# A change to a kernel

A Trainium2 kernel in raw Bass. Each change is traced through the code before it is run; then its result is given, and at the end why.

## The inputs

From the reference program:

~~~python
D_MODEL = 1024
BATCH = 1
SEQ = 512
DEPTH = 2
CHUNK = 64
N_MIXERS = 2
N_CONV_LAYERS = (DEPTH + 1) // 2
N_SSD_LAYERS = DEPTH // 2
N_MOD = 6
EPS = 1e-6
SC_WIDTH = 3
M_EXPAND = 2
M_D_INNER = M_EXPAND * D_MODEL
M_HEAD_DIM = 64
M_N_HEADS = M_D_INNER // M_HEAD_DIM
M_N_GROUPS = 8
M_HEADS_PER_GROUP = M_N_HEADS // M_N_GROUPS
M_D_STATE = 128
M_CONV_WIDTH = 4
M_CONV_DIM = M_D_INNER + 2 * M_N_GROUPS * M_D_STATE
M_IN_DIM = M_D_INNER + M_CONV_DIM + M_N_HEADS
SSD_CHUNK = CHUNK
D_FF = -(-8 * D_MODEL // (3 * 256)) * 256
DEPTH_2 = 1
ATTN_HEAD_DIM = 64
ATTN_WIDTH = D_MODEL // 2
ATTN_HEADS = ATTN_WIDTH // ATTN_HEAD_DIM
LEFT_CHUNKS = 8
BAND = (LEFT_CHUNKS + 1) * CHUNK
REL_CLIP = 128
N_REL = 2 * REL_CLIP + 1
DN_HEAD_DIM = 128
DN_WIDTH = D_MODEL - ATTN_WIDTH
DN_HEADS = DN_WIDTH // DN_HEAD_DIM
CONV_WIDTH = 4
MIX_WIDTH = ATTN_WIDTH + DN_WIDTH
IN_PROJ_WIDTH = 3 * ATTN_WIDTH + 4 * DN_WIDTH + 2 * DN_HEADS
PEER_HEADS = 8
PEER_KEY_DIM = 256
N_KEYS = 128
def setup_inputs(seed=0):
    out = dict(first_inputs(seed))
    for name, value in second_inputs(seed + 1).items():
        if name != "x":
            out[name + "_2"] = value
    return out
def setup_inputs(seed=0):
    import zlib
    import numpy as np
    out = dict(_drawn_inputs(seed))
    spreads = {}
    factors = {'m_conv_b': 5.794,
     'm_d': 3.007,
     'm_norm_g': 21.043,
     'norm1_gain_2': 8.0,
     'attn_q_gain_2': 8.0,
     'attn_k_gain_2': 8.0,
     'attn_out_gain_2': 64.0,
     'dn_a_log_2': 3.987,
     'dn_dt_bias_2': 3.005,
     'dn_out_gain_2': 22.99,
     'norm2_gain_2': 42.302,
     'peer_query_gain_2': 41.256,
     'attn_rel_bias_2': 5.626}
    for name, (base, spread) in spreads.items():
        noise = np.random.default_rng([zlib.crc32(name.encode()), seed]).standard_normal(out[name].shape)
        drawn = base * np.exp(spread * noise) if base else spread * noise
        out[name] = jnp.asarray(drawn.astype(out[name].dtype))
    for name, factor in factors.items():
        out[name] = (out[name] * factor).astype(out[name].dtype)
    return out
~~~

## The kernel

This version passes the check below. Parts that the changes do not touch are left out, as marked.

~~~python
from contextlib import ExitStack
import concourse.bass as bass
from concourse import mybir
ALU = mybir.AluOpType
ACT = mybir.ActivationFunctionType
F32 = mybir.dt.float32
F32R = mybir.dt.float32r
U32 = mybir.dt.uint32
AX_X = mybir.AxisListType.X
D = 1024
S = 512
FF = 2816
KF = 22
EPS = 1e-6
# ... lines 15 to 28 left out
CIDENT, CTRI, CTRIS, CBLK, CONES, CGT = 0, 1, 2, 3, 4, 5
# ... lines 30 to 36 left out
    def tick(self, key):
        self.n += 1
        self.value[key] = self.n
        return self.sem, 1
    def at(self, key):
        return self.sem, self.value.get(key, 0)
# ... lines 43 to 48 left out
    def tick(self, key, slot=0):
        self.n[slot] += 16
        self.value[key] = (self.sems[slot], self.n[slot])
        return self.sems[slot], 16
    def at(self, key):
        return self.value.get(key, (self.sems[0], 0))
class Ring:
    def __init__(self, items, book):
        self.items, self.no, self.keys = items, {}, []
        book.append(self)
    def begin(self):
        self.keys = []
    def claim(self, key):
        self.no[key] = len(self.keys)
        self.keys.append(key)
        return self.items[self.no[key] % len(self.items)]
# ... lines 65 to 76 left out
    def claim(self, key, banks):
        i = self.turn.get(banks, 0)
        self.turn[banks] = i + 1
        b = banks[i % len(banks)]
        self.where[key] = (b, self.n[b])
        self.n[b] += 1
        return self.aps[b]
    def __getitem__(self, key):
        return self.aps[self.where.get(key, (0, 0))[0]]
    def vacant(self, key):
        b, n = self.where[key]
        return self.sems[b], n
    def release(self, key):
        return self.sems[self.where.get(key, (0, 0))[0]], 1
    def done(self, key):
        b, n = self.where.get(key, (0, -1))
        return self.sems[b], n + 1
class Unissued:
    def then_inc(self, sem, value):
        return self
class Engine:
    def __init__(self, e):
        self.e, self.known = e, {}
    def wait_ge(self, sem, value):
        if value > self.known.get(sem.name, 0):
            self.known[sem.name] = value
            if self.e is not None:
                self.e.wait_ge(sem, value)
    def mm(self, o, a, b, start=True, stop=True, skip=False):
        if self.e is None:
            return Unissued()
        return self.e.matmul(o, a, b, start=start, stop=stop, skip_group_check=skip)
# ... lines 109 to 112 left out
    def act(self, o, a, func, bias=0.0, scale=1.0, accum=None):
        if self.e is None:
            return Unissued()
        if accum is None:
            return self.e.activation(o, a, func, bias=bias, scale=scale)
        return self.e.activation(o, a, func, bias=bias, scale=scale, accum_out=accum)
# ... lines 119 to 122 left out
    def ts(self, o, a, s1, op0, s2=None, op1=None):
        if self.e is None:
            return Unissued()
        if op1 is None:
            return self.e.tensor_scalar(o, a, s1, None, op0)
        return self.e.tensor_scalar(o, a, s1, s2, op0, op1)
# ... lines 129 to 161 left out
def build(nc, t, out):
    ctx = ExitStack()
    with ctx:
        book = []
        new_sem = lambda name: ctx.enter_context(nc.semaphore(name))
        signal = lambda name: Signal(new_sem(name), book)
# ... lines 168 to 170 left out
        psum = ctx.enter_context(nc.psum_tensor("psum", [128, 8, 512], F32))
# ... lines 172 to 176 left out
        at = [0]
# ... lines 178 to 215 left out
        def cc(name, i=0, n=1):
            a = COL[name] + i
            return col[:, a:a + n]
# ... lines 219 to 222 left out
        ones = const[:, CONES, :]
        gt_ = const[:, CGT, :]
        ps = Psum([psum[:, i, :] for i in range(8)], [new_sem(f"bank{i}_free") for i in range(8)], book)
        ga = Psum(tmp[3:6], [new_sem(f"ga{i}_free") for i in range(3)], book)
        sq = Psum(tmp[0:3], [new_sem(f"sq{i}_free") for i in range(3)], book)
# ... lines 228 to 230 left out
        PIECES, pc = [], {}
        def piece(name, src, k=8):
            pc[name] = len(PIECES)
            PIECES.append((src, k))
        def out_pieces(half, src, groups):
            for kk in range(8):
                for k0, nk in groups:
                    piece(("out", half, kk, k0), src[kk, :, k0 * 128:(k0 + nk) * 128], nk)
        FGROUPS, MGROUPS, GROUP = [(0, 8), (8, 8), (16, 6)], [(0, 8), (8, 8)], [(0, 8)]
        for kk in range(8):
            for part in range(3):
                piece(("conv", kk, part), t["ain"][8 * part + kk])
        out_pieces(0, t["aout"], GROUP)
        for kk in range(KF):
            for part in range(2):
                piece(("ffn", 1, kk, part), t["fin"][0, 2 * kk + part])
        out_pieces(1, t["fout"], FGROUPS)
        piece("dt", t["mdt"])
        for n in range(32):
            piece(("xbc", n), t["mxbc"][n])
        for kk in range(16):
            piece(("z", kk), t["mz"][kk])
# ... lines 253 to 260 left out
        for f in range(2):
            for what, kk in HALF:
                if f == 0:
                    SPLIT.append(len(PIECES))
                piece(("half", f, what, kk), t["fout2"][kk] if what == "out" else t["fin"][1, 2 * kk + (what == "up")])
            for n in range(12):
                piece(("qkv", f, n), t["win2"][n])
            piece(("ba", f), t["win2ba"])
            for n in range(12):
                piece(("dn", f, n), t["win2"][12 + n])
            for m in range(4):
# ... lines 272 to 279 stand in the diff
        due, credit = 16, 0.0
        for p in range(NP):
            if p >= 2 and due < 144:
                credit += 1.0 if p < 34 else 0.5
                while credit >= 1 and due < 144:
                    LOADS.append(("ada", due))
                    if due % 4 == 3:
                        FIN.setdefault(p, []).append(due // 4)
# ... lines 288 to 295 left out
        w_hi, w_lo, gemm = signal("w_hi"), signal("w_lo"), signal("gemm")
        ada_step, ada_mm, mod_ok = signal("ada_step"), signal("ada_mm"), signal("mod_ok")
        col_in, const_in, x_in = landed("col_landed"), landed("const_landed"), landed("x_landed")
        csil_ok = signal("csil")
# ... lines 300 to 305 left out
        def sp_load(e, i):
            kind, n = LOADS[i]
            s = slot_of(i)
            if former(i) >= 0:
                old, m = LOADS[former(i)]
                if old == "w":
                    e.wait_ge(*(w_lo.at(m) if m in SPLIT_NO else gemm.at(m)))
# ... lines 313 to 321 left out
        def act_ahead(e):
# ... lines 323 to 329 left out
            if q >= 3:
                e.wait_ge(*gemm.at(SPLIT[q - 3]))
            e.act(w_tile(p)[1], raw[slot_of(NUMBER["w", p])][:, 0:n], ACT.Copy).then_inc(*w_hi.tick(p))
# ... lines 333 to 348 left out
        def dve_ada(e, n, src):
# ... lines 350 to 356 left out
            for i in range(2):
                ck = csil[:, c0 + 2 * p + i:c0 + 2 * p + i + 1]
                w = src[:, 512 * i:512 * i + 512]
                if p == 0 and i == 0:
                    e.ts(acc, w, ck, ALU.mult).then_inc(*ada_step.tick((n, 0)))
                else:
                    e.wait_ge(*ada_step.at((n, 0) if i else n - 1))
                    e.stt(acc, w, ck, acc, ALU.mult, ALU.add).then_inc(*ada_step.tick(n if i else (n, 0)))
# ... lines 365 to 372 left out
        def dve_fin(e, j):
# ... lines 374 to 376 left out
            e.tt(mod[:, o:o + 4], ps["mod", j][:, 0:4], bias, ALU.add).then_inc(*ps.release(("mod", j)))
        def pe_gemm(e, p, o, rhs, k0=0, start=True, stop=True, ready=None, own=None):
# ... lines 379 to 381 left out
            for i in range(k) if own is None else own:
# ... lines 383 to 388 left out
                if i == k - 1:
                    ins.then_inc(*gemm.tick(p))
# ... lines 391 to 397 left out
        sq_ok, ln_ok, rs_ok, dve_b, h_hi, h_lo, x_ok, der_ok = [
# ... lines 399 to 425 left out
        def act_square(e, key, src):
            b = sq.claim(key, (0, 1, 2))
            e.wait_ge(*sq.vacant(key))
            e.act(b, src, ACT.Square).then_inc(*sq_ok.tick(key))
        def pe_stat(e, key, o, mat, start, stop):
            e.wait_ge(*const_in.at(0))
            e.wait_ge(*sq_ok.at(key))
            e.mm(o, mat, sq[key], start, stop).then_inc(*sq.release(key))
        def act_rstd(e, name, last, n, r, width=512):
            e.wait_ge(*sq.done(last))
            e.act(r, ps[name][:, 0:width], ACT.Ln, bias=cc("eps"), scale=1.0 / n).then_inc(*ps.release(name))
            e.wait_ge(*ps.done(name))
            e.act(r, r, ACT.Exp, scale=-0.5).then_inc(*rs_ok.tick(name))
# ... lines 439 to 457 left out
        def dve_pre(e, i):
            if i:
                dve_ahead(e)
            for k in range(10):
# ... lines 462 to 470 left out
                if k > 1:
                    m = k - 2
                    e.wait_ge(*h_hi.at((i, m)))
                    e.stt(hlr[:, m, :], h_b(m), shift(i, m), hhf[:, m, :], ALU.add, ALU.subtract).then_inc(
# ... lines 475 to 487 left out
        def pe_out(e, i, groups, rhs, ready, norm=True, behind_first=None):
# ... lines 489 to 500 left out
            if norm:
                e.wait_ge(*sq.done(("post", i, 6)))
                e.mm(stat, ones, ysum, True, False)
                pe_stat(e, ("post", i, 7), stat, ones, False, True)
        def act_out(e, i, groups, made=0):
            for kk in range(8):
                for k0, nk in groups[0 if kk else made:]:
                    act_ahead(e)
                e.wait_ge(*gemm.at(pc["out", i, kk, groups[-1][0]]))
                if kk:
                    act_square(e, ("post", i, kk), ps["y", i, kk])
                else:
                    e.act(ysum, ps["y", i, kk], ACT.Square).then_inc(*sq_ok.tick(("post", i, kk)))
# ... lines 514 to 517 left out
        def act_y(e, i, kk):
            e.wait_ge(*der_ok.at((i, "post")))
            e.act(yT[:, kk, :], ps["y", i, kk], ACT.Copy, scale=post(i, kk)).then_inc(*ps.release(("y", i, kk)))
        def dve_out(e, i, groups, made=0):
# ... lines 522 to 528 left out
            for k in range(9):
# ... lines 530 to 532 left out
                if k:
                    e.wait_ge(*y_sc.at((i, k - 1)))
                    e.tt(xT[:, k - 1, :], xT[:, k - 1, :], yT[:, k - 1, :], ALU.add).then_inc(*x_ok.tick((i, k - 1)))
        def pool_out(e, i):
            for kk in range(1, 7):
                key = "post", i, kk
                e.wait_ge(*sq_ok.at(key))
                if kk > 1:
                    e.wait_ge(*sq.done(("post", i, kk - 1)))
                e.tt(ysum, ysum, sq[key], ALU.add).then_inc(*sq.release(key))
        at[0] = BASE
# ... lines 544 to 595 left out
        at[0] = BASE
# ... lines 597 to 636 left out
        at[0] = BASE
# ... lines 638 to 684 left out
            def done(ins):
                step[0] += 1
                ins.then_inc(*sig.tick((tag, "soft", step[0])))
                e.wait_ge(*sig.at((tag, "soft", step[0])))
# ... lines 689 to 812 left out
        def dve_ssd_a(e, n):
# ... lines 814 to 825 left out
            e.ts(segb[p], segb[p], 0.0, ALU.min).then_inc(*s_min.tick(n))
# ... lines 827 to 834 left out
        def act_ssd_a(e, n):
# ... lines 836 to 840 left out
            e.act(ceb[p], ps[k2], ACT.Exp).then_inc(*ps.release(k2))
            e.wait_ge(*s_min.at(n))
            e.act(segb[p], segb[p], ACT.Exp).then_inc(*s_exp.tick(n))
# ... lines 844 to 846 left out
            e.act(btk[p], ps[k1][:, 128:256], ACT.Copy).then_inc(*ps.release(k1))
# ... lines 848 to 889 left out
        def dve_ssd_b(e, n):
            g, c = ITS[n]
            kept = st[g % 2]
            if c == 3:
                e.wait_ge(*s_y.at(n))
                for u in range(2):
                    kk = 2 * g + u
                    e.stt(xs[:, kk, :], xs[:, kk, :], cc("md", kk), ps["sy", g, u], ALU.mult, ALU.add).then_inc(
                        *ps.release(("sy", g, u)))
            elif c:
# ... lines 900 to 904 left out
                e.tt(kept, ps["ss", g, c][:, 0:256], kept, ALU.add).then_inc(*ps.release(("ss", g, c)))
        def act_ssd_b(e, n):
            g, c = ITS[n]
            if c == 0:
                e.wait_ge(*s_st.at(n))
                e.act(st[g % 2], ps["ss", g, 0][:, 0:256], ACT.Copy).then_inc(*ps.release(("ss", g, 0)))
        def pe_norm_pair(e, g, banks):
            o = ps.claim(("zn", g), banks)
            e.wait_ge(*ps.vacant(("zn", g)))
            e.wait_ge(*sq.done(("zn", g, 0)))
            pe_stat(e, ("zn", g, 1), o, ones, True, True)
        def pool_pair_sum(e, g):
            e.wait_ge(*sq_ok.at(("zn", g, 1)))
            e.tt(sq["zn", g, 1], sq["zn", g, 1], sq["zn", g, 0], ALU.add).then_inc(*sq.release(("zn", g, 0)))
# ... lines 919 to 922 left out
        def dve_apply(e, kk):
            g = kk // 2
            e.wait_ge(*rs_ok.at(("zn", g)))
            e.stt(xs[:, kk, :], xs[:, kk, :], cc("mng", kk), rst[g % 2], ALU.mult, ALU.mult).then_inc(*n_ok.tick(kk))
# ... lines 927 to 932 left out
        def act_z(e, kk):
            b = ga.claim(("z", kk), (0, 1, 2))
            e.wait_ge(*ga.vacant(("z", kk)))
            e.wait_ge(*gemm.at(pc["z", kk]))
# ... lines 937 to 986 left out
        def act_pair_log(e, g):
            e.wait_ge(*sq.done(("zn", g, 1)))
            e.act(rst[g % 2], ps["zn", g], ACT.Ln, bias=cc("eps"), scale=1.0 / 256).then_inc(*ps.release(("zn", g)))
        def act_pair_root(e, g):
            e.wait_ge(*ps.done(("zn", g)))
            e.act(rst[g % 2], rst[g % 2], ACT.Exp, scale=-0.5).then_inc(*rs_ok.tick(("zn", g)))
# ... lines 993 to 1021 left out
        at[0] = hi_at
        o_f, o_r = [tiles(a, 16) for a in take_r(8192)]
        ol_r = tiles(take_r(8192, xs_at)[1], 16)
        def act_o(e, tiles_of):
            for kk in tiles_of:
# ... lines 1027 to 1029 left out
                e.act(o_r[:, kk, :], xs[:, kk, :], ACT.Copy).then_inc(*o_hi.tick(kk))
# ... lines 1031 to 1036 left out
        part = [slice(128 * j, 128 * j + 128) for j in range(4)]
# ... lines 1038 to 1049 left out
        H = tiles(room(2048), 8)
# ... lines 1051 to 1060 left out
        keys = tiles(room(256), 2)
        iota, qrs = room(16), room(32)
# ... lines 1063 to 1084 left out
        SB = [ring_mem[5], ring_mem[6], over[:, 2048:4096], over[:, 0:2048]]
        nine = lambda a: [a[:, 512 * i:512 * i + 512] for i in range(9)]
        spare_set = [kv_mem[:, 512 * i:512 * i + 512] for i in range(8)] + [merge(H[:, 4:6, :])]
# ... lines 1088 to 1095 left out
        HB, AVB, ATB, QGB, SCB, QSB = (2, 3, 4, 5, 6, 7), (2,), (3, 4), (4, 5, 6), (2, 3), (7,)
        PJB = ((0, 1, 5, 6, 7), (5, 6, 7))
        rel_in, lvl_in, key_in = landed("rel_landed"), landed("levels_landed"), landed("keys_landed", 2)
        t_h, q_ok, rel_ok, keys_ok = [
            signal(n) for n in ("h_tail", "qk_normed", "rel_masked", "keys_scaled")]
        s_ok, s_max, s_e, s_nrm, s_t, av_ok, aog_ok = [
            signal(n) for n in ("scores", "score_max", "probs", "probs_normed", "probs_turned", "att_values",
                                "att_normed")]
        ba_act, ba_dve, ba_pe = signal("ba_act"), signal("ba_dve"), signal("ba_pe")
# ... lines 1105 to 1111 stand in the diff
        a_hi, hy_ok = signal("half_gated"), signal("half_out")
        g_dot, g_gelu, g_act, g_diag, g_mm = [
            signal(n) for n in ("dots", "gelu", "gated", "diag", "expert_added")]
        def par(*programs):
            live = list(programs)
            while live:
                live = [g for g in live if next(g, True) is None]
                if live:
                    yield
        def wait_steps(n):
            for _ in range(n):
                yield
# ... lines 1124 to 1126 left out
        def pe_plain(e, p, o, rhs, ready=None):
            w = raw[slot_of(NUMBER["w", p])]
            e.wait_ge(*w_in.at(("w", p)))
            for k in range(8):
                if ready is not None:
                    e.wait_ge(*ready(k))
                ins = e.mm(o, w[:, part[0]] if k == 0 else w[:, 128 * k:128 * k + 128], rhs(k), k == 0, k == 7)
            ins.then_inc(*gemm.tick(p))
        def pe_pair_stat(e, key, o, mat, start, stop):
            e.wait_ge(*sq_ok.at(key))
            e.mm(o, mat, sq[key][:, 0:256], start, False)
            e.mm(o, mat, sq[key][:, 256:512], False, stop).then_inc(*sq.release(key))
        hrows = lambda k: H[:, k, :]
# ... lines 1140 to 1145 left out
        def pe_norm(e, i, f, banks):
# ... lines 1147 to 1150 left out
            for s in range(7):
                for m in ((0, 1), (2,), (3,))[s] if s < 3 else ():
                    pe_pair_stat(e, ("tn", i, f, m), o[:, 0:256], ones, m == 0, m == 3)
                yield
        def act_norm(e, i, f):
            for s in range(8):
                for m in ((0, 1), (2,), (3,))[s] if s < 3 else ():
                    e.wait_ge(*x_half(i, f, 2 * m + 1))
                    b = sq.claim(("tn", i, f, m), (0, 1, 2))
                    e.wait_ge(*sq.vacant(("tn", i, f, m)))
                    e.act(pairs(b), xT[:, 2 * m:2 * m + 2, half_of(f)], ACT.Square).then_inc(*sq_ok.tick(("tn", i, f, m)))
                if s == 4:
                    act_rstd(e, ("tn", i, f), ("tn", i, f, 3), D, norm_r(i, f), 256)
                for k in range(4 * (s - 6), 4 * (s - 6) + 4) if s >= 6 else ():
                    e.wait_ge(*dve_b.at(("tn", i, f, k)))
                    e.act(norm_at(i, f, k), norm_at(i, f, k), ACT.Identity, bias=shift(i, k)).then_inc(*t_h.tick((i, f, k)))
# ... lines 1167 to 1174 left out
        def pe_half_out(e, f, kk):
# ... lines 1176 to 1199 left out
            ins.then_inc(*gemm.tick(p))
# ... lines 1201 to 1227 left out
        def act_half(e, f):
            for s in range(0 if f else 8):
                for m in ((0, 1), (2,), (3,))[s] if s < 3 else ():
                    e.wait_ge(*x_half(3, f, 2 * m + 1))
                    b = sq.claim(("tn", 3, f, m), (0, 1, 2))
                    e.wait_ge(*sq.vacant(("tn", 3, f, m)))
                    e.act(pairs(b), xT[:, 2 * m:2 * m + 2, half_of(f)], ACT.Square).then_inc(*sq_ok.tick(("tn", 3, f, m)))
# ... lines 1235 to 1244 left out
            for s, (what, kk) in enumerate(HALF):
# ... lines 1246 to 1249 left out
                if j is not None:
                    if f:
                        g = a1[:, j % 2, :]
                        if j > 1:
                            e.wait_ge(*gemm.at(pc["half", f, "out", 2 * j - 3]))
# ... lines 1255 to 1258 left out
                    e.wait_ge(*gemm.at(p))
                    e.act(g, ps["gate", f, j], ACT.Silu).then_inc(*ps.release(("gate", f, j)))
                j = up_of_pair(what, kk)
                if j is not None and f == 0:
                    if j > 1:
                        e.wait_ge(*gemm.at(pc["half", f, "out", 2 * j - 3]))
                    e.wait_ge(*ps.done(("up", f, j)))
                    e.act(a2r[:, j % 2, :], ga["hg", f, j], ACT.Copy).then_inc(*a_hi.tick((f, j)))
                yield
            for b in range(4):
# ... lines 1269 to 1271 left out
                e.wait_ge(*sq.vacant(key))
                e.act(sq[key], ps["hy", f, b], ACT.Square).then_inc(*sq_ok.tick(key))
# ... lines 1274 to 1282 left out
        def dve_half(e, f):
# ... lines 1284 to 1304 left out
            for s, (what, kk) in enumerate(HALF):
# ... lines 1306 to 1310 left out
                if made is not None:
                    g = a1[:, made % 2, :] if f else ga["hg", f, made]
                    e.wait_ge(*ps.done(("gate", f, made)))
                    e.wait_ge(*gemm.at(pc["half", f, what, kk]))
# ... lines 1315 to 1321 left out
            for b in range(5):
# ... lines 1323 to 1327 left out
                if b:
                    x = xT[:, 2 * b - 2:2 * b, half_of(f)]
                    e.wait_ge(*y_sc.at((3, f, b - 1)))
                    e.tt(x, x, y_of(f)[:, 2 * b - 2:2 * b, :], ALU.add).then_inc(*x_ok.tick((3, f, b - 1)))
# ... lines 1332 to 1345 left out
        def pe_qkv(e, f):
            for s in range(15):
# ... lines 1348 to 1353 left out
                if 0 <= n < 8:
# ... lines 1355 to 1360 left out
                    e.wait_ge(*sq_ok.at(("rn", f, n)))
                    ins = e.mm(ps[key][:, us], blk, sq[key][:, us])
                    if u:
                        ins.then_inc(*sq.release(key))
# ... lines 1365 to 1373 left out
        def act_qkv(e, f):
            for s in range(15):
                n = s - 1
                if 0 <= n < 12:
                    e.wait_ge(*gemm.at(pc["qkv", f, n]))
                    o = ps["qkv", f, n][:, 0:256]
                    if n < 8:
                        key = "rn", f, n // 2
                        if n % 2 == 0:
                            sq.claim(key, (0, 1, 2))
                            e.wait_ge(*sq.vacant(key))
                        e.act(sq[key][:, half_of(n % 2)], o, ACT.Square).then_inc(*sq_ok.tick(("rn", f, n)))
                        e.act(qk_at(n, f), o, ACT.Copy).then_inc(*ps.release(("qkv", f, n)))
                    else:
                        b = ga.claim(("v", f, n), (0, 1, 2))
                        e.wait_ge(*ga.vacant(("v", f, n)))
                        e.act(b[:, 0:256], o, ACT.Copy).then_inc(*ps.release(("qkv", f, n)))
# ... lines 1391 to 1623 left out
        def dve_dnp(e, f):
            for s in range(18):
# ... lines 1626 to 1635 left out
                if 0 <= d < 12:
# ... lines 1637 to 1643 left out
                    for tap, n in ((2, 1), (1, 2), (0, 3)):
# ... lines 1645 to 1648 left out
                        e.stt(y[:, n:256], b[:, 0:256 - n], w(tap), y[:, n:256], ALU.mult, ALU.add).then_inc(
                            *(d_conv.tick((key, tap)) if tap else ga.release(key)))
                d = s - 5
                if 0 <= d < 8 and d % 2:
# ... lines 1653 to 1655 left out
                    e.wait_ge(*sq.done(("dnn", f, g)))
                    e.ts(R4[g], ps["dnn", f, g], EPS, ALU.add).then_inc(*ps.release(("dnn", f, g)))
# ... lines 1658 to 1746 left out
        def act_invert(e, c):
# ... lines 1748 to 1750 left out
            e.act(dcy, ps["decay", c], ACT.Exp).then_inc(*ps.release(("decay", c)))
            yield
            if c:
                e.wait_ge(*i_pe.at((c, "reach")))
                e.act(GB, ps["reach", c], ACT.Exp).then_inc(*ps.release(("reach", c)))
            yield
            yield from wait_steps(15)
        def dve_invert(e, c):
# ... lines 1759 to 1791 left out
            e.stt(v4(DT), v4(ps["xt", c]), -1.0, each(ident), ALU.mult, ALU.add).then_inc(*ps.release(("xt", c)))
# ... lines 1793 to 1843 left out
        def act_advance(e, c):
# ... lines 1845 to 1849 left out
            e.act(Vn, ps["vn", c], ACT.Copy).then_inc(*ps.release(("vn", c)))
            yield
            e.wait_ge(*a_pe.at((c, "o")))
            e.act(mixd[:, :, cs], v4(ps["o", c]), ACT.Copy).then_inc(*ps.release(("o", c)))
            if c == 0:
                e.wait_ge(*a_pe.at((0, "kv")))
                e.act(Sst, ps["kv", 0], ACT.Copy).then_inc(*ps.release(("kv", 0)))
            yield
        def dve_advance(e, c):
# ... lines 1859 to 1869 left out
            if c in (1, 2):
# ... lines 1871 to 1875 left out
                e.tt(Sst, ps["kv", c], Sst, ALU.add).then_inc(*ps.release(("kv", c)))
            yield
        def pe_post(e, f):
            yield
            for g in range(2):
# ... lines 1881 to 1883 left out
                pe_stat(e, key, o, ones, True, True)
# ... lines 1885 to 1895 left out
        def dve_post(e, f):
            yield from wait_steps(3)
            for g in range(2):
                e.wait_ge(*rs_ok.at(("dm", f, g)))
                y = merge(mixd[:, 2 * g:2 * g + 2, :])
                e.stt(y, y, cc("dog"), rst[g], ALU.mult, ALU.mult).then_inc(*mix_ok.tick((f, g, 0)))
# ... lines 1902 to 1910 left out
        def pe_wo(e, f):
            for s in range(9):
                if s < 8:
# ... lines 1914 to 1916 left out
                    pe_plain(e, pc[key], o[:, 0:256], lambda k: qT[:, k, :] if k < 4 else mixd[:, k - 4, :],
                             (lambda k: mix_at(f, k)) if s == 0 else None)
                yield
        def dve_wo(e, f):
            if f == 0:
                dve_derived_post(e, 4)
            for s in range(9):
                if s:
                    key = "wo", f, s - 1
                    x = xT[:, s - 1, half_of(f)]
                    e.wait_ge(*der_ok.at((4, "post")))
                    e.wait_ge(*gemm.at(pc[key]))
# ... lines 1929 to 1935 stand in the diff
                    o = ps.claim(key, QGB)
                    e.wait_ge(*ps.vacant(key))
                    pe_plain(e, pc[key], o[:, 0:256], hrows, (lambda k: t_h.at((5, f, k))) if s == 0 else None)
                n = s - 2
                if 0 <= n < 16:
                    if n % 2 == 0:
                        ps.claim(("sc", f, n // 2), SCB)
                        e.wait_ge(*ps.vacant(("sc", f, n // 2)))
                    e.wait_ge(*keys_ok.at(1))
                    e.wait_ge(*ps.done(("pq", f, n)))
                    for j in range(2):
                        ins = e.mm(ps["sc", f, n // 2][:, part[2 * j + n % 2]], ga["pq", f, n][:, part[j]], keys[:, n % 2, :])
                    ins.then_inc(*ga.release(("pq", f, n)))
                    if n == 0:
                        ps.claim(("qs", f), QSB)
                        e.wait_ge(*ps.vacant(("qs", f)))
                    if n % 2:
                        b = sq["pq", f, n // 2]
                        e.wait_ge(*sq_ok.at(("pq", f, n)))
                        for j in range(2):
                            a = 8 * j + n // 2
                            e.mm(ps["qs", f][:, a:a + 1], b[:, part[j]], ones[:, 0:1], True, False)
                            ins = e.mm(ps["qs", f][:, a:a + 1], b[:, part[2 + j]], ones[:, 0:1], False, True)
# ... lines 1959 to 1964 stand in the diff
                    key = "pq", f, n
                    if n % 2 == 0:
                        sq.claim(("pq", f, n // 2), (0, 1, 2))
                        e.wait_ge(*sq.vacant(("pq", f, n // 2)))
                    b = sq["pq", f, n // 2]
                    e.wait_ge(*gemm.at(pc[key]))
                    e.act(b[:, half_of(n % 2)], ps[key][:, 0:256], ACT.Square).then_inc(*sq_ok.tick(key))
                    b = ga.claim(key, (0, 1, 2))
                    e.wait_ge(*ga.vacant(key))
                    e.act(b[:, 0:256], ps[key][:, 0:256], ACT.Copy).then_inc(*ps.release(key))
                n = s - 3
                if 0 <= n < 16 and n % 2:
                    e.wait_ge(*ga.done(("pq", f, n)))
                    key = "sc", f, n // 2
                    for j in range(2):
                        e.act(SB[2 * f + j][:, 128 * n - 128:128 * n + 128], ps[key][:, half_of(j)], ACT.Copy).then_inc(
                            *(ps.release(key) if j else sc_ok.tick((2 * f, n // 2))))
                if s == 19:
                    e.wait_ge(*ps.done(("qs", f)))
                    q = qrs[:, 16 * f:16 * f + 16]
                    e.act(q, q, ACT.Ln).then_inc(*ln_ok.tick(("qs", f)))
                    e.wait_ge(*ln_ok.at(("qs", f)))
# ... lines 1987 to 1992 stand in the diff
                    for u in range(2):
                        e.ts(keys[:, u, :], keys[:, u, :], cc("pqg", u), ALU.mult).then_inc(*keys_ok.tick(u))
                if s == 18:
                    e.wait_ge(*sq.done(("pq", f, 7)))
                    e.ts(qrs[:, 16 * f:16 * f + 16], ps["qs", f][:, 0:16], 1.0 / 256, ALU.mult, EPS,
                         ALU.add).then_inc(*ps.release(("qs", f)))
                yield
        def pe_tok(e, c):
            for u in range(2):
                key = "htk", c, u
                o = ps.claim(key, QGB)
                e.wait_ge(*ps.vacant(key))
                e.wait_ge(*t_h.at((5, c // 2, 7)))
                for k in range(4):
                    ins = e.tr(o[:, part[k]], H[:, 4 * u + k, part[c % 2]], ident)
# ... lines 2008 to 2010 left out
        def act_tok(e, c):
            yield
            for u in range(2):
# ... lines 2014 to 2016 left out
                e.act(htk[c % 2][:, 512 * u:512 * u + 512], ps["htk", c, u], ACT.Copy).then_inc(*ps.release(("htk", c, u)))
# ... lines 2018 to 2028 left out
        def act_topk(e, c):
            yield from wait_steps(32)
            e.wait_ge(*k_dve.at((c, "gate_in")))
            e.act(gates[c % 2], gates[c % 2], ACT.Exp).then_inc(*k_gate.tick(c))
            yield
        def dve_topk(e, c):
            f, j = c // 2, c % 2
            Sc, cand = tiles(SB[c], 16), tiles(SB[c], 8)
            va = vals.rearrange("p (h two) n -> p h two n", two=2)
# ... lines 2038 to 2044 stand in the diff
                    e.wait_ge(*k_dve.at((c, "ranked", 2 * h + 1)))
                    e.tt(cand[:, h, :].rearrange("p (a b) -> p a b", a=16), va[:, h, 0, :].unsqueeze(2).broadcast_to([128, 16, 16]),
                         va[:, h, 1, :].unsqueeze(1).broadcast_to([128, 16, 16]), ALU.add).then_inc(*k_dve.tick((c, "cand", h)))
                    e.wait_ge(*k_dve.at((c, "cand", h)))
                    dve_top16(e, c, "best", h, cand[:, h, :], tv[:, h, :], tpos[:, h, :])
                    yield
                dve_found(e, c, q, 0, ia)
# ... lines 2052 to 2058 left out
            e.wait_ge(*q_rs.at(f))
            e.wait_ge(*k_dve.at((c, "above")))
            e.tt(g3, g3, qrs[:, 16 * f + 8 * j:16 * f + 8 * j + 8].unsqueeze(2).broadcast_to([128, 8, 16]),
                 ALU.mult).then_inc(*k_dve.tick((c, "gate_in")))
            e.wait_ge(*k_gate.at(c))
            e.red(sm8[:, 0:8], g3, ALU.add).then_inc(*k_dve.tick((c, "gate_sum")))
# ... lines 2065 to 2069 left out
        def dve_found(e, c, q, u, ia):
            own = slice(32 * q, 32 * q + 32)
            pos = merge(tpos)[:, own]
            scores = SB[c][:, 512 * q:512 * q + 512]
            e3 = scores.rearrange("p (k a) -> p k a", a=16)
            e4 = scores.rearrange("p (h k a) -> p h k a", h=2, k=16)
            if u == 0:
# ... lines 2077 to 2080 left out
                e.ts(tab[:, own], pos, 4, ALU.logical_shift_right).then_inc(*k_dve.tick((c, "tab", q, u)))
            else:
                e.ts(tab[:, own], pos, 15, ALU.bitwise_and).then_inc(*k_dve.tick((c, "tab", q, u)))
# ... lines 2084 to 2086 left out
            e.wait_ge(*key_in.at("iota"))
# ... lines 2088 to 2093 left out
            e.red((taf if u else ea)[:, own], e3, ALU.add).then_inc(*k_dve.tick((c, "sum", q, u)))
            e.wait_ge(*k_dve.at((c, "sum", q, u)))
            if u:
                e.stt(ea[:, own], ea[:, own], 128.0, taf[:, own], ALU.mult, ALU.add).then_inc(*k_dve.tick((c, "ea", q)))
# ... lines 2098 to 2101 left out
        def pe_main(e, f):
            yield from pe_norm(e, 4, f, HB)
            yield from pe_qkv(e, f)
            yield from par(pe_att(e, f), both(wait_steps(16 * f), pe_dnp(e, f)))
            yield from par(pe_invert(e, 2 * f), pe_invert(e, 2 * f + 1), pe_aog(e, f))
# ... lines 2107 to 2111 left out
            yield from par(pe_pq(e, f), both(pe_tok(e, 2 * f), pe_tok(e, 1) if f == 0 else wait_steps(3)),
                           both(wait_steps(AGAIN_AT), pe_norm(e, 3, 1, (1,)) if f == 0 else iter(())))
        def act_main(e, f, ranks=iter(())):
# ... lines 2115 to 2117 left out
            if f == 0:
                e.dma(merge(keys), t["keys"]).then_inc(*key_in.tick("keys", 0))
                e.dma(iota, t["iota"]).then_inc(*key_in.tick("iota", 1))
            yield from act_qkv(e, f)
            yield from par(act_att(e, f), both(wait_steps(16 * f), act_dnp(e, f)))
            yield from par(act_invert(e, 2 * f), act_invert(e, 2 * f + 1), act_aog(e, f))
            yield from act_advance(e, 2 * f)
            yield from act_advance(e, 2 * f + 1)
            yield from act_post(e, f)
# ... lines 2127 to 2133 stand in the diff
                dve_derived(e, 4)
            yield from dve_norm(e, 4, f)
            yield from dve_qkv(e, f)
            yield from par(dve_att(e, f), both(wait_steps(16 * f), dve_dnp(e, f)))
            yield from par(dve_invert(e, 2 * f), dve_invert(e, 2 * f + 1), dve_aog(e, f))
            yield from dve_advance(e, 2 * f)
            yield from dve_advance(e, 2 * f + 1)
            yield from dve_post(e, f)
            yield from dve_wo(e, f)
            if f == 0:
# ... lines 2144 to 2150 stand in the diff
            for _ in range(n):
                some(steps, each)
                yield
        def both(a, b):
            yield from a
            yield from b
        GROUPS = 128 // GG
# ... lines 2158 to 2162 left out
        for n in range(512):
            if n == FROM_SEVENTH:
                turn_of = [NRING - 1] + turn_of
            if n == FROM:
                turn_of = list(range(NRING, LAST)) + turn_of
            if n == FROM_LAST:
                turn_of = [LAST] + turn_of
            slot_no.append(turn_of[0])
            turn_of = turn_of[1:] + turn_of[:1]
            prev.append(last_use.get(slot_no[n]))
# ... lines 2173 to 2179 stand in the diff
            if n < FIRST_STEPS:
                return s % 6 > 0
            return 16 <= s < 124 and s % (3 if n < 224 else 8 if n < 256 else 16) == 1
        by_pe = [n for n in range(512) if not own_add(n)]
        turn = {n: i for i, n in enumerate(by_pe)}
        added = lambda n: g_own.at(n) if own_add(n) else g_mm.at(n)
        stored = landed("stored", 2)
        def pool_gather(e):
# ... lines 2188 to 2212 left out
        def act_gate(e, c, grp):
# ... lines 2214 to 2219 left out
            e.act(d, d, ACT.Copy, scale=gates[c % 2][:, grp:grp + 1]).then_inc(*g_act.tick((c, grp)))
        def act_diag(e, c, grp):
# ... lines 2222 to 2224 left out
            for i in range(GG):
# ... lines 2226 to 2230 left out
                e.act(diag[k % 8], ident, ACT.Copy, scale=d[:, i:i + 1]).then_inc(*g_diag.tick(n + i))
# ... lines 2232 to 2260 left out
        def dve_add(e, c, grp):
            for i in range(GG):
# ... lines 2263 to 2268 left out
                if before:
                    e.wait_ge(*g_own.at(before[-1]))
                    e.stt(fin_out, v, g, fin_out, ALU.mult, ALU.add).then_inc(*g_own.tick(n))
                else:
                    for u in range(2):
                        e.wait_ge(*stored.at((c - 1, u)))
                    e.ts(fin_out, v, g, ALU.mult).then_inc(*g_own.tick(n))
        def dve_finish(e, c):
            e.wait_ge(*g_mm.at(128 * c + 127))
            e.wait_ge(*g_own.at(max(n for n in range(128 * c, 128 * c + 128) if own_add(n))))
            for u in range(2):
                f = fin_out[:, 512 * u:512 * u + 512]
                e.tt(f, ps["acc", c, u], f, ALU.add).then_inc(*ps.release(("acc", c, u)))
# ... lines 2282 to 2286 left out
            for u in range(2):
# ... lines 2288 to 2290 left out
                e.tt(f, ps["xo", c, u], f, ALU.add).then_inc(*ps.release(("xo", c, u)))
# ... lines 2292 to 2310 left out
        def pe_experts(e):
            main = both(pe_half(e, 1), pe_main(e, 1))
            before_rows(main, iter(()))
            for g, (c, grp) in enumerate(ALL_GROUPS):
                if grp == 0:
                    ranks = iter(()) if c == 3 else wait_steps(33)
# ... lines 2317 to 2326 left out
        def act_experts(e, ranks):
# ... lines 2328 to 2330 left out
            for g, (c, grp) in enumerate(ALL_GROUPS):
                if grp == 0:
                    ranks = iter(()) if c == 3 else ranked[c + 1]
# ... lines 2334 to 2341 left out
        def dve_experts(e, ranks):
# ... lines 2343 to 2345 left out
            for g, (c, grp) in enumerate(ALL_GROUPS):
                if grp == 0:
                    ranks = iter(()) if c == 3 else ranked[c + 1]
# ... lines 2349 to 2382 left out
        def act_program(e):
# ... lines 2384 to 2387 left out
            e.act(csil[:, 0:8], cc("c", 0, 8), ACT.Silu).then_inc(*csil_ok.tick("c"))
            e.act(csil[:, 8:16], cc("c2", 0, 8), ACT.Silu).then_inc(*csil_ok.tick("c2"))
# ... lines 2390 to 2401 left out
            ranks = act_topk(e, 0)
            drive(act_main(e, 0, ranks))
            act_experts(e, ranks)
        def dve_program(e):
# ... lines 2406 to 2426 left out
            ranks = dve_topk(e, 0)
# ... lines 2428 to 2551 left out
~~~

## The check

Each version is built for the chip and then run in the instruction-level simulator with its race detector on. The run must end, and the outputs must be finite and agree with the reference within bounds. A version can fail by a data race, a semaphore race, a deadlock, NaN or inf, wrong values, a read of memory that it has not written, or a refusal by the build. The simulator fills memory that was never written with NaN and refuses most reads of bytes that still belong to an earlier tile. The race detector takes semaphore waits and drains, with what follows from them, as order. Queue order serves between TensorE's matmuls and transposes, except in the row-tile case below; on another engine it does not order a compute instruction's write after an earlier compute instruction's read, whatever the distance. It also counts as data races, when nothing orders them, two engines on one PSUM bank and 32-partition quadrant, reads included; two matmuls from different row tiles of one tiling mode into one bank and quadrant; and two Pool instructions in which different Q7 cores both read or both write the same 16 partitions, the cores being counted from each operand's start partition. A wait on an engine's compute instruction covers its earlier compute instructions. Most reads of SBUF or PSUM bytes last written under another tensor's name are refused, padding included.

## Change 1, to the kernel above

~~~diff
--- before.py
+++ after.py
@@ -272,8 +272,9 @@
                 piece(("dz", f, m), t["win2"][24 + m])
             for kk in range(8):
                 piece(("wo", f, kk), t["wout2"][kk])
-            for kk in range(16):
-                piece(("pq", f, kk), t["pq"][kk])
+            for j in range(1 if f else 2):
+                for kk in range(16):
+                    piece(("pq", f, kk + 16 * j), t["pq"][kk])
         NP = len(PIECES)
         SPLIT_NO = {p: q for q, p in enumerate(SPLIT)}
         LOADS, FIN = [("ada", n) for n in range(16)], {}
@@ -1105,7 +1106,7 @@
         d_conv, d_silu, d_ok = signal("dn_conv"), signal("dn_silu"), signal("dn_normed")
         turned, i_pe, i_dve = signal("kv_turned"), signal("inv_products"), signal("inv_masked")
         a_pe, a_dve, mix_ok = signal("adv_products"), signal("adv_updated"), signal("dn_mix")
-        sc_pe, q_rs = signal("key_scores"), signal("query_rstd")
+        qs_ok, q_rs = signal("query_sums"), signal("query_rstd")
         k_dve, k_gate, idx_ok, gate_ok, sc_ok = [
             signal(n) for n in ("ranked", "gate_exp", "experts_found", "gates", "scores_in")]
         tk_pe, f_pe, f_g, f_add = [signal(n) for n in ("turned_h", "turned_x", "gate_row", "out_added")]
@@ -1929,7 +1930,83 @@
                     e.wait_ge(*x_half(4, f, s - 1))
                     e.stt(x, ps[key][:, 0:256], post(4, s - 1), x, ALU.mult, ALU.add).then_inc(*ps.release(key))
                 yield
+        def pe_pq_first(e):
+            for s in range(20):
+                if s < 16:
+                    j, h = s // 8, s % 8
+                    key = "pqh", s
+                    o = ps.claim(key, QGB)
+                    e.wait_ge(*ps.vacant(key))
+                    for u in range(2):
+                        pe_plain(e, pc["pq", 0, 16 * j + 2 * h + u], o[:, part[u]], lambda k: H[:, k, part[j]],
+                                 (lambda k: t_h.at((5, 0, k))) if s == 0 and u == 0 else None)
+                n = s - 2
+                if 0 <= n < 16:
+                    j, h = n // 8, n % 8
+                    o = ps.claim(("sc", 0, n), SCB)
+                    e.wait_ge(*ps.vacant(("sc", 0, n)))
+                    e.wait_ge(*keys_ok.at(1))
+                    e.wait_ge(*ps.done(("pqh", n)))
+                    for u in range(2):
+                        ins = e.mm(o[:, part[u]], ga["pqh", n][:, part[u]], keys[:, u, :])
+                    ins.then_inc(*ga.release(("pqh", n)))
+                    if n == 0:
+                        ps.claim(("qs", 0), QSB)
+                        e.wait_ge(*ps.vacant(("qs", 0)))
+                    e.wait_ge(*sq_ok.at(("pqh", n)))
+                    a = 8 * j + h
+                    b = sq["pqh", n]
+                    e.mm(ps["qs", 0][:, a:a + 1], b[:, part[0]], ones[:, 0:1], True, False)
+                    e.mm(ps["qs", 0][:, a:a + 1], b[:, part[1]], ones[:, 0:1], False, True).then_inc(*sq.release(("pqh", n)))
+                yield
+        def act_pq_first(e):
+            for s in range(20):
+                n = s - 1
+                if 0 <= n < 16:
+                    key = "pqh", n
+                    j, h = n // 8, n % 8
+                    b = sq.claim(key, (0, 1, 2))
+                    e.wait_ge(*sq.vacant(key))
+                    e.wait_ge(*gemm.at(pc["pq", 0, 16 * j + 2 * h + 1]))
+                    e.act(b[:, 0:256], ps[key][:, 0:256], ACT.Square).then_inc(*sq_ok.tick(key))
+                    b = ga.claim(key, (0, 1, 2))
+                    e.wait_ge(*ga.vacant(key))
+                    e.act(b[:, 0:256], ps[key][:, 0:256], ACT.Copy).then_inc(*ps.release(key))
+                n = s - 3
+                if 0 <= n < 16:
+                    j, h = n // 8, n % 8
+                    e.wait_ge(*ga.done(("pqh", n)))
+                    e.act(SB[j][:, 256 * h:256 * h + 256], ps["sc", 0, n][:, 0:256], ACT.Copy).then_inc(*ps.release(("sc", 0, n)))
+                if s == 19:
+                    for j in range(2):
+                        if j:
+                            e.wait_ge(*ps.done(("qs", 0)))
+                        else:
+                            e.wait_ge(*qs_ok.at(0))
+                        q = qrs[:, 8 * j:8 * j + 8]
+                        e.act(q, q, ACT.Ln).then_inc(*ln_ok.tick(("qs", j)))
+                    for j in range(2):
+                        q = qrs[:, 8 * j:8 * j + 8]
+                        e.wait_ge(*ln_ok.at(("qs", j)))
+                        ins = e.act(q, q, ACT.Exp, scale=-0.5)
+                    ins.then_inc(*q_rs.tick(0))
+                yield
+        def dve_pq_first(e):
+            for s in range(20):
+                if s == 0:
+                    e.wait_ge(*key_in.at("keys"))
+                    for u in range(2):
+                        e.ts(keys[:, u, :], keys[:, u, :], cc("pqg", u), ALU.mult).then_inc(*keys_ok.tick(u))
+                if s in (12, 18):
+                    j = int(s == 18)
+                    e.wait_ge(*sq.done(("pqh", 8 * j + 7)))
+                    ins = e.ts(qrs[:, 8 * j:8 * j + 8], ps["qs", 0][:, 8 * j:8 * j + 8], 1.0 / 256, ALU.mult, EPS, ALU.add)
+                    ins.then_inc(*(ps.release(("qs", 0)) if j else qs_ok.tick(0)))
+                yield
         def pe_pq(e, f):
+            if f == 0:
+                yield from pe_pq_first(e)
+                return
             for s in range(20):
                 if s < 16:
                     key = "pq", f, s
@@ -1959,6 +2036,9 @@
                         ins.then_inc(*sq.release(("pq", f, n // 2)))
                 yield
         def act_pq(e, f):
+            if f == 0:
+                yield from act_pq_first(e)
+                return
             for s in range(20):
                 n = s - 1
                 if 0 <= n < 16:
@@ -1987,6 +2067,9 @@
                     e.act(q, q, ACT.Exp, scale=-0.5).then_inc(*q_rs.tick(f))
                 yield
         def dve_pq(e, f):
+            if f == 0:
+                yield from dve_pq_first(e)
+                return
             for s in range(20):
                 if s == 0 and f == 0:
                     e.wait_ge(*key_in.at("keys"))
@@ -2038,7 +2121,7 @@
             ia = vif.rearrange("p (h two) n -> p h two n", two=2)
             for q in range(4):
                 for h in (2 * q, 2 * q + 1):
-                    e.wait_ge(*(ps.done(("sc", f, h)) if j else sc_ok.at((c, h))))
+                    e.wait_ge(*(ps.done(("sc", f, h if f else 8 * j + h)) if j or f == 0 else sc_ok.at((c, h))))
                     for a in (2 * h, 2 * h + 1):
                         dve_top16(e, c, "ranked", a, Sc[:, a, :], vals[:, a, :], vidx[:, a, :])
                         yield
@@ -2127,7 +2210,7 @@
             yield from wait_steps(9)
             yield from act_norm(e, 5, f)
             yield from par(act_pq(e, f), both(act_tok(e, 2 * f), act_tok(e, 1) if f == 0 else wait_steps(3)),
-                           both(wait_steps(RANK_AT), first(ranks, 14 if f else 12, 2)),
+                           both(wait_steps(RANK_AT if f else 3), first(ranks, 14, 2)),
                            both(wait_steps(AGAIN_AT), act_norm(e, 3, 1) if f == 0 else iter(())))
         def dve_main(e, f, ranks=iter(())):
             if f == 0:
@@ -2144,7 +2227,7 @@
                 dve_derived(e, 5)
                 dve_derived_post(e, 5)
             yield from dve_norm(e, 5, f)
-            yield from par(dve_pq(e, f), both(wait_steps(RANK_AT), first(ranks, 14 if f else 12, 2)),
+            yield from par(dve_pq(e, f), both(wait_steps(RANK_AT if f else 3), first(ranks, 14, 2)),
                            both(wait_steps(AGAIN_AT), dve_norm(e, 3, 1) if f == 0 else iter(())))
         RANK_AT, AGAIN_AT = 6, 4
         def first(steps, n, each):
@@ -2173,7 +2256,7 @@
             last_use[slot_no[n]] = n
         g_in = landed("expert_landed", len(SLOTS))
         g_own = signal("expert_added_own")
-        EARLY, LEFT = 10, 9
+        EARLY, LEFT = 7, 5
         FIRST_STEPS = len(HALF) + 2 - EARLY
         def own_add(n):
             s = n % 128
~~~

### Trace

1. The hunks, in order.
- Pieces: `("pq", 0, ·)` grows from 16 to 32 weight pieces; `NP` and `LOADS` grow.
- Signal `sc_pe` is replaced by `qs_ok`.
- New `pe_pq_first`, `act_pq_first`, `dve_pq_first`: PSUM keys `("pqh", s)` on `QGB` (4, 5, 6), `("sc", 0, n)` on `SCB` (2, 3), `("qs", 0)` on `QSB` (7); rings `sq`, `ga`; `SB[0]`, `SB[1]`, `qrs`, `keys`; signals `gemm`, `sq_ok`, `ln_ok`, `q_rs`, `qs_ok`, `keys_ok`.
- `pe_pq`, `act_pq`, `dve_pq` branch to these for `f == 0`.
- `dve_topk` waits on `ps.done(("sc", 0, 8 * j + h))` for `f == 0`.
- `act_main`, `dve_main`: for `f == 0` ranking starts at step 3, with 14 rounds of 2.
- `EARLY, LEFT` go from 10, 9 to 7, 5.

2. Projection banks. Trip s = 0 writes `o[:, part[0]]` then `o[:, part[1]]` from pieces 0 and 1; s = 8 uses pieces 16, 17 with `H[:, k, part[1]]`; s = 15 uses pieces 30, 31. All exist after hunk 1, and piece `kk + 16` loads `t["pq"][kk]` again, so head h gets the same weights for both j. Do two groups in one bank spoil each other? Group u = 0 ends at `k == 7` before group u = 1 opens with `k == 0`. The Trainium skill, "PSUM — Partial Sum Buffer", says a first matmul clears the bank's written-bits and not its data, so columns 0:128 survive. ScalarE reads both blocks after `gemm.at(pc["pq", 0, 16 * j + 2 * h + 1])`, the tick of the later group. The next tenant waits in `ps.vacant(key)` for the Copy's `ps.release(key)`, which covers the earlier Square. The bank is safe.

3. Rings `sq` and `ga`. `act_pq_first` writes `b[:, 0:256]` of each; TensorE reads only `part[0]` and `part[1]`, columns 0:256, so no unwritten byte is read. The reads follow `sq_ok.at(("pqh", n))` and `ps.done(("pqh", n))`. Trip n = 3 reuses the slot of n = 0 after `sq.vacant` and `ga.vacant`, released by TensorE at its step 2, earlier than ScalarE's step 4. `act_norm(e, 3, 1)` claims from the same `sq` ring at steps 4 to 6, and `pe_norm` releases those at TensorE steps 5 to 7, each awaited one slot turn later; no cycle forms there.

4. Scores. `("sc", 0, n)` alternates banks 2, 3. ScalarE reads columns 0:256 after `ga.done(("pqh", n))`, ticked on the second matmul. It writes `SB[j][:, 256 * h:256 * h + 256]`: n = 0 fills 0:256 of `SB[0]`, n = 15 fills 1792:2048 of `SB[1]`. The old layout put blocks n − 1 and n at `128 * n - 128`, which is 256·h for n = 2h + 1; the layouts agree.

5. Ranking order. Chunk 0, head h waits on `ps.done(("sc", 0, h))`, released at ScalarE step h + 3. A head yields three times, a q-round at least six plus whatever `dve_found` adds; at two yields a step from step 3, VectorE reaches head h no earlier than about step 3 + 1.5h. The copy it waits for does not depend on later VectorE work, apart from `keys_ok` at step 0. ScalarE advances `act_topk` 28 of its 32 `wait_steps`, so it issues nothing there. No deadlock shows. `sc_ok.at((c, h))` remains in use only for f = 1, where `act_pq` still ticks it.

6. Bank 7, the writes. `ps.claim(("qs", 0), QSB)` happens once, at n = 0, and all sixteen column groups share that claim. With n = s − 2:
- step 2 writes column 0;
- step 9 (n = 7) writes column 7;
- step 10 (n = 8) writes column 8, step 11 column 9, step 12 column 10;
- step 17 (n = 15) writes column 15.
The output partitions are the 128 columns of `b[:, part[0]]`, so all four quadrants are written every time.

7. Bank 7, the reads. The old code read it once, at `s == 18`, after `sq.done(("pq", f, 7))`, the last matmul. The new code reads twice: `if s in (12, 18)`. At s = 12, j = 0, VectorE waits on `sq.done(("pqh", 7))` and reads `ps["qs", 0][:, 0:8]` on 128 partitions. That wait orders the read after the writes of n = 0 to 7 only.

8. Is the s = 12 read ordered against the writes of n = 8 to 15?
- Write before read? VectorE's waits before it are `key_in`, ranking waits `ps.done(("sc", 0, h))` for h ≤ 4, its own waits within the ranking, and those of `dve_norm(e, 3, 1)` from steps 4 onward. In `par`, `dve_pq` runs first in step 12. Even `ps.done(("sc", 0, 7))` follows ScalarE step 10, which has waited for `ga.done(("pqh", 7))` and for the projection of s = 9; both precede TensorE step 10. Nothing printed reaches the write of n = 8, still less n = 15.
- Read before write? The read ticks `qs_ok.tick(0)`. Its one waiter is ScalarE at `s == 19`. TensorE's waits for n = 15 are `ps.vacant(("sc", 0, 15))` (ScalarE step 16), `ps.done(("pqh", 15))` and `sq_ok` (ScalarE step 16), and `keys_ok.at(1)` (VectorE step 0). None descends from VectorE step 12. For n = 8 the waits come from ScalarE step 9 and earlier.
The columns differ, 0:8 against 8:16, but the Trainium skill, "PSUM — Partial Sum Buffer", says two engines on one bank and quadrant collide even on disjoint columns, and the check counts that as a data race. The read and the writes of n = 8 to 15 are unordered by construction, whatever the timing.

9. The s = 18 read waits on `sq.done(("pqh", 15))`, the last write, and releases the bank. `act_pq_first` then takes `qs_ok.at(0)` for columns 0:8 of `qrs` and `ps.done(("qs", 0))` for 8:16. Key `("qs", 1)` of `ln_ok` is ticked again by `act_pq` for f = 1. If `at` reads a value left from an earlier dry pass, the key could point at the later tick; here the tick precedes the wait in the same pass and overwrites the value, so the wait gets the fresh count. Both Exp instructions are covered by `q_rs.tick(0)` on the second.

10. Left out: the uses of `EARLY` and `LEFT`, any use of `sc_pe`, and the `LOADS` slot order for the extra pieces. The f = 0 branch in the old `dve_pq` becomes dead code.

11. Weighing. The new instructions use Copy, Square, Ln, Exp, fp32 matmul and `tensor_scalar` with one PSUM input, so no printed line points to a build refusal. Steps 2 to 5 and 9 close. Step 8 stays open on every schedule: VectorE's read of bank 7 at s = 12 has no semaphore path to or from TensorE's writes of columns 8 to 15. The forecast is a data race, reported as a PSUM bank conflict on bank 7.

Verdict before the run: it fails with a data race (chance of passing: 6 in 100).

### Result

The version failed with a data race.

~~~text
PsumBankConflict: PSUM bank conflict (core 0): PE WRITE(psum) and the earlier DVE READ(psum) both use PSUM bank 7, partitions 0-31, and nothing orders them: the earlier instruction is DVE instruction #1565 and engine PE is only synchronized with DVE instructions through #1456.
Prior Instruction I-21273 : DVE TensorScalarPtr wait:S[sq1_free]>=34 out=[dt.float32@tail_65_set+20624:[[37256, 128], [1, 8]]] in=[dt.float32@psum_set+3584:[[4096, 128], [1, 8]], 0.00390625, 0.000001] op0=AluOpType.mult reverse0=False op1=AluOpType.add reverse1=False apply_transpose=False is_tensor_scalar_addr=False is_scalar_tensor_tensor=False is_tensor_tensor_scan=False negate_second_output=False  update:S[query_sums]++1
Current Instruction I-8282 :  PE Matmult wait:S[square]>=113 out=[dt.float32@psum_set+3592:[[4096, 128], [1, 1]]] in=[dt.float32@arena_set+512:[[15944, 128], [1, 1]], dt.float32@arena_set+10822:[[15944, 128], [1, 128]]] start_tensor_calc=True stop_tensor_calc=False tile_size=(128, 128) tile_position=(0, 0) 
~~~

## Trying a fix

Step 8 found it: DVE #1565, waiting `sq1_free` >= 34, is the s = 12 read of columns 0:8; PE's write at byte 3592, waiting `square` >= 113, is column 8. The read belongs behind n = 15, since ScalarE takes neither half before `s == 19` and TensorE need not stall.

~~~diff
--- before.py
+++ after.py
@@ -1998,7 +1998,6 @@
                     for u in range(2):
                         e.ts(keys[:, u, :], keys[:, u, :], cc("pqg", u), ALU.mult).then_inc(*keys_ok.tick(u))
-                if s in (12, 18):
-                    j = int(s == 18)
-                    e.wait_ge(*sq.done(("pqh", 8 * j + 7)))
+                for j in range(2) if s == 18 else ():
+                    e.wait_ge(*sq.done(("pqh", 15)))
                     ins = e.ts(qrs[:, 8 * j:8 * j + 8], ps["qs", 0][:, 8 * j:8 * j + 8], 1.0 / 256, ALU.mult, EPS, ALU.add)
                     ins.then_inc(*(ps.release(("qs", 0)) if j else qs_ok.tick(0)))
~~~

Both reads now follow the last of the sixteen column writes, and the second still releases bank 7 after the first, so no TensorE write is left unordered. `qs_ok` keeps its tick and its waiter. Ranking gets 28 resumptions before s = 18 and likely does not reach `q_rs.at(f)` in them, so no cycle is expected. What remains is a hidden fault in the left-out load order or in the uses of `EARLY` and `LEFT`. Chance of passing: 80 in 100.

The patched version deadlocked.

~~~text
DeadlockException: Deadlock detected!
simulate(): machine quiescent with 8 timeline(s) still parked — deadlock:
  Core 0: DVE waits for PE, PE waits for ACT, ACT waits for DVE.
  Core 0: DVE is stuck at I-22741 (TensorTensor, kernel.py:122): turned_x (Sem201) is 0 and must be >= 1. PE I-9803 (Matmult, kernel.py:108) would add 1, but comes 4 instructions after I-9799, where PE is stuck; 15 more instructions would add to it.
  Core 0: PE is stuck at I-9799 (EventSemaphore, just before kernel.py:108): bank7_free (Sem107) is 66 and must be >= 67. ACT I-15239 (Activation, kernel.py:117) would add 1, but comes 28 instructions after I-15196, where ACT is stuck; 18 more instructions would add to it.
[cut]
~~~

### A second try, on top of the first

The bank conflict is gone; the first cause held, and a fault it hid now shows. DVE waits for `turned_x` (0, needs 1), so it likely stands in `dve_finish` of chunk 0. PE's transposes for it stand behind `bank7_free`, 66 of 67; ACT's release is 28 instructions beyond where ACT waits for DVE. ACT's own line is cut. Likely that tenant belongs to main program 1, and ACT needs a main step that DVE issues after the finish. The change moves the two against each other: `EARLY`, 10 to 7, lengthens `FIRST_STEPS` by 3 and likely starts the rows 3 main steps sooner. Bank turns keep their parity: the projections still claim `QGB` 16 times, the scores claim `SCB` 16 times for 8. `LEFT` = 5 is 33 − 28 and stays; `EARLY` needs its old alignment.

~~~diff
--- before.py
+++ after.py
@@ -2256,5 +2256,5 @@
         g_in = landed("expert_landed", len(SLOTS))
         g_own = signal("expert_added_own")
-        EARLY, LEFT = 7, 5
+        EARLY, LEFT = 10, 5
         FIRST_STEPS = len(HALF) + 2 - EARLY
         def own_add(n):
~~~

With `EARLY` at 10, `FIRST_STEPS`, `own_add` and likely the place of each finish among the main steps are those of the passing kernel, so bank 7 should be released before PE wants it. The 28 early ranking rounds and the five left keep the aim of the change. The risk is the left-out code that uses `EARLY` and `LEFT`: it may want the two closer together. The extra weight loads could also hide a fault after this point. Chance of passing: 77 in 100.

The patched version passed the check.

The patched version passed; it was not run on a chip. The first patch cures the bank conflict: both reads follow the last write. The 3592 in the message counts fp32 elements, not bytes: bank 7 starts at element 7 · 512 = 3584. It gives up the s = 12 read, which `s == 19` never used early. The second patch takes back `EARLY` = 7; the passing run bears out that this value brought the deadlock, but the tenant of bank 7 and the 3-step shift were guessed from left-out lines. That the matmuls which DVE waits for are transposes, and the chunk, are not shown either: kernel.py:108 is the `matmul` of `mm`. `EARLY` = 10 without the first patch was not run.

## Why change 1 failed

The rule is in the message and in the Trainium skill, "PSUM — Partial Sum Buffer", and they agree: two engines need an order on one bank and quadrant, even on disjoint columns. The earlier passing kernel read the bank once, at `s == 18`, after the last matmul.

The second fault goes by another rule: a wait for a vacant bank closes a cycle if the release stands, in its engine's queue, behind a wait for an instruction that cannot run before the claimer has passed its own wait. With `EARLY` = 10 the original kernel and the last version run without that cycle; how `EARLY` orders the main steps and the expert rows stands in left-out lines.

By the same page a chip is harmed by the conflict too when the accesses overlap: error status 1004 and mostly wrong read data (not run).

The trace in hindsight. Step 10 is false in part: it lists the uses of `EARLY` as left out, but `FIRST_STEPS = len(HALF) + 2 - EARLY` is printed, and `own_add` tests `FIRST_STEPS`. This does not bear on the race, but it does bear on the deadlock behind it: the trace weighed the last hunk nowhere. Step 5's "No deadlock shows" looked at the ranking alone. Steps 6 to 8 decided the first result.

Step 8's "None descends from VectorE step 12" omits ScalarE's waits on `dve_b` at its steps 10 and 11, whose ticks stand in left-out lines. For n = 8 it holds, since those waits come from ScalarE step 9; for later n no run shows it.

The runs show that the build accepts the kernel. The patched version keeps the shared `ln_ok` key `("qs", 1)` of step 9 and the 32 pieces of step 2 as the change wrote them, which settles both in the simulator only.

To carry over. When a change adds an access to a PSUM bank that another engine is still using, such as an early read of a tile that TensorE is filling, list that engine's accesses to the same bank and quadrants, and look for an order, by semaphore waits or drains, between each and the new one. Disjoint columns do not separate them; a different bank or quadrant does. When it also moves a constant that sets how two programs interleave, trace the bank claims of both at the new alignment.
